# A change to a kernel

A Trainium2 kernel in Tile. Each change is traced through the code before it is run; then its result is given, and at the end why.

## The inputs

From the reference program:

~~~python
D_MODEL = 2048
BATCH = 1
SEQ = 256
DEPTH = 1
DEC_BATCH = 8
DEC_SEQ = 1
PAST_LEN = 2048
PAGE_SIZE = 128
D_A = 512
S5_GROUP = 16
G_A = D_A // S5_GROUP
P_A = 64
D_B = 512
H_B = 8
GM_CHUNK = 128
D_C = 1024
HD_C = 64
H_C = D_C // HD_C
N_C = 128
G_C = 2
K_C = 4
SSD_CHUNK = 128
D_XBC = D_C + 2 * G_C * N_C
D_FF = 5632
K_F = 3
N_IN = D_A + 2 * D_B + D_C + D_XBC + H_C + 3 * D_MODEL
EPS = 1e-6
kernel_name = "hybrid_s5_gmlp_ssd_convffn_step"
_first_inputs = setup_inputs
_narrow_inputs = setup_inputs
~~~

The reference program's inputs, by name, type and shape:

~~~text
x_prompt: float32 [1, 256, 2048]
x_sample: float32 [8, 1, 2048]
c_prompt: float32 [1, 2048]
c_sample: float32 [8, 2048]
state_s5_re: float32 [1, 8, 32, 64]
state_s5_im: float32 [1, 8, 32, 64]
state_ssm: float32 [1, 8, 16, 64, 128]
state_ssd_conv: float32 [1, 8, 3, 1536]
state_ffn_conv: float32 [1, 8, 2, 11264]
w_mod: float32 [1, 2048, 12288]
b_mod: float32 [1, 12288]
g_mix: float32 [1, 2048]
w_in: float32 [1, 2048, 10256]
s5_lam_re: float32 [1, 32, 64]
s5_lam_im: float32 [1, 32, 64]
s5_log_dt: float32 [1, 32]
s5_b_re: float32 [1, 32, 64, 16]
s5_b_im: float32 [1, 32, 64, 16]
s5_c_re: float32 [1, 32, 16, 64]
s5_c_im: float32 [1, 32, 16, 64]
s5_d: float32 [1, 512]
s5_w_glu: float32 [1, 512, 512]
gm_g_v: float32 [1, 512]
gm_w_s: float32 [1, 8, 128, 128]
gm_b_s: float32 [1, 8, 128]
ssd_conv_w: float32 [1, 4, 1536]
ssd_conv_b: float32 [1, 1536]
ssd_dt_bias: float32 [1, 16]
ssd_a_log: float32 [1, 16]
ssd_d: float32 [1, 16]
ssd_g_norm: float32 [1, 1024]
w_pa: float32 [1, 512, 2048]
w_pb: float32 [1, 512, 2048]
w_pc: float32 [1, 1024, 2048]
w_out: float32 [1, 2048, 2048]
g_ffn: float32 [1, 2048]
ffn_w_up: float32 [1, 2048, 11264]
ffn_conv_w: float32 [1, 3, 11264]
ffn_conv_b: float32 [1, 11264]
ffn_w_down: float32 [1, 5632, 2048]
g_final: float32 [2048]
~~~

## The kernel

This version passes the check below. Parts that the changes do not touch are left out, as marked.

~~~python
import math
from collections import deque
import numpy as np
import concourse.bass as bass
import concourse.tile as tile
from concourse import mybir
from concourse.masks import make_identity
F32 = mybir.dt.float32
F32R = mybir.dt.float32r
BF16 = mybir.dt.bfloat16
AF = mybir.ActivationFunctionType
ALU = mybir.AluOpType
AX = mybir.AxisListType
PSUM = bass.MemoryType.PSUM
DRAM = bass.MemoryType.DRAM
P = 128
D = 2048
KD = 16
NP = 256
NB = 8
T = NP + NB
NH = 16
NST = 16
EPS = 1e-6
AHEAD = 3
BRK = None
NFF = 44
NGA = 4
FFP = [(0, 24), (24, 20)]
KSTEPS = [(0, 2), (2, 2), (4, 4), (8, 4), (12, 4)]
PAR = [("b_mod", 96), ("g_mix", 16), ("g_ffn", 16), ("g_final", 16), ("lam_re", 16), ("lam_im", 16),
       ("log_dt", 16), ("s5_d", 4), ("g_v", 4), ("cw", 48), ("cb", 12), ("ssd_d", 8), ("g_norm", 8),
       ("ws00", 4), ("bs0", 4), ("fcw", 264), ("fcb", 88), ("dtb", 1), ("alog", 1)]
PAR_OFF = {}
# ... lines 35 to 38 left out
NPAR = _o
NPAR1 = 112
def _feat(a):
    return np.asarray(a).reshape(-1, P).T
def _pieces(w, kk):
    K, N = w.shape
    a = w.reshape(K // (P * kk), kk, P, N // 256, 256).transpose(3, 0, 2, 1, 4)
    return np.ascontiguousarray(a).reshape(-1, P, kk * 256)
DT = -1
def cuts(s):
    if s == len(KSTEPS) - 1:
        return [[g] for g in (8, 9, 10, 11, DT, 0, 1, 2, 3, 4, 5, 6, 7, *range(12, 12 + NGA))]
    n = 4 // KSTEPS[s][1]
    out = [[DT]]
    for lo, hi in ((0, 6), (6, 12 + NGA)):
        out += [list(range(a, min(a + n, hi))) for a in range(lo, hi, n)]
    return out[1:] + out[:1]
def pack(i):
    f = lambda n: np.asarray(i[n])
    z32 = lambda *s: np.zeros(s, np.float32)
    A = {}
    x = np.concatenate([f("x_prompt")[0], f("x_sample")[:, 0]], 0)
    A["x"] = np.ascontiguousarray(x.reshape(T, 4, 4, P).transpose(1, 3, 2, 0))
    c = np.concatenate([f("c_prompt"), f("c_sample")], 0)
    A["c"] = np.ascontiguousarray(c.reshape(9, KD, P).transpose(2, 1, 0))
    wm = f("w_mod")[0]
    for s, (k0, nk) in enumerate(KSTEPS):
        w2 = wm[:, :4096].reshape(2 * nk, 8 // nk, P, 2, D)
        A[f"w_m{s}"] = np.ascontiguousarray(
            w2[..., P * k0:P * (k0 + nk)].transpose(3, 0, 2, 1, 4)).reshape(2 * 2 * nk, P, 1024)
    A["w_mod2"] = np.ascontiguousarray(
        wm[:, 4096:].reshape(KD, P, 4, 2, 1024).transpose(2, 0, 3, 1, 4)).reshape(128, P, 1024)
    wi = f("w_in")[0]
    ua, ub, vb, z, xbc, dt, ga, gb, gc = np.split(
        wi, np.cumsum([512, 512, 512, 1024, 1536, 16, 2048, 2048]), axis=1)
    wa = np.concatenate([xbc, ua, vb, ub, gb[:, :256 * NGA]], 1)
    dtp = z32(D, P)
    dtp[:, :16] = dt
    for s, (k0, nk) in enumerate(KSTEPS):
        r = slice(P * k0, P * (k0 + nk))
        v = [np.concatenate([dtp[r] if g == DT else wa[r, 256 * g:256 * g + 256] for g in gs], 1)
             for gs in cuts(s)]
        A[f"w_a{s}"] = np.concatenate([a.reshape(nk, P, -1).transpose(1, 0, 2).reshape(-1) for a in v])
    A["w_gb"] = _pieces(gb[:, 256 * NGA:], 4)
    A["w_ga"] = _pieces(ga, 4)
    A["w_gc"] = _pieces(gc, 4)
    A["w_z"] = _pieces(z, 4)
    A["w_glu"] = _pieces(f("s5_w_glu")[0], 4)
    A["w_pa"] = _pieces(f("w_pa")[0], 4)
    A["w_pb"] = _pieces(f("w_pb")[0], 4)
    A["w_pc"] = _pieces(f("w_pc")[0], 4)
    A["w_out"] = _pieces(f("w_out")[0], 4)
    wu = f("ffn_w_up")[0].reshape(D, 2, NFF, P).transpose(0, 2, 1, 3).reshape(D, 2 * NFF * P)
    for n, (p0, np_) in enumerate(FFP):
        A[f"w_up{n}"] = _pieces(wu[:, 256 * p0:256 * (p0 + np_)], 4)
        A[f"w_down{n}"] = _pieces(f("ffn_w_down")[0][P * p0:P * (p0 + np_)], 4)
    st = lambda a: np.asarray(a).reshape(NST, P).T
    par = z32(P, NPAR)
    def put(n, a):
        o, w = PAR_OFF[n]
        par[: a.shape[0], o:o + w] = a
# ... lines 100 to 107 left out
    put("g_v", _feat(f("gm_g_v")[0]))
    put("cw", np.concatenate([_feat(f("ssd_conv_w")[0, k]) for k in range(4)], 1))
    put("cb", _feat(f("ssd_conv_b")[0]))
    put("ssd_d", _feat(np.repeat(f("ssd_d")[0], 64)))
    put("g_norm", _feat(f("ssd_g_norm")[0]))
    put("ws00", _feat(np.repeat(f("gm_w_s")[0, :, 0, 0], 64)))
    put("bs0", _feat(np.repeat(f("gm_b_s")[0, :, 0], 64)))
    put("fcw", np.concatenate([_feat(f("ffn_conv_w")[0, k]) for k in range(3)], 1))
    put("fcb", _feat(f("ffn_conv_b")[0]))
    put("dtb", f("ssd_dt_bias")[0][:, None])
    put("alog", f("ssd_a_log")[0][:, None])
    A["par"] = par
    bbd, cbd = z32(2, 2, 64, NST, 2, 16), z32(2, 2, 64, NST, 2, 16)
    for r, (b, cc) in enumerate((("s5_b_re", "s5_c_re"), ("s5_b_im", "s5_c_im"))):
        bv = f(b)[0].reshape(NST, 2, 64, 16)
# ... lines 123 to 140 left out
OUTS = {"y": (4, P, 4 * T), "s5p": (P, 32), "s5s": (P, 256), "ssm_p": (P, 1024), "ssm_s": (8, P, 1024),
# ... lines 142 to 161 left out
def build(tc, I, O):
    nc = tc.nc
    V, S, G, TE = nc.vector, nc.scalar, nc.gpsimd, nc.tensor
    from contextlib import ExitStack
    es = ExitStack()
    pool = lambda name, bufs, **kw: es.enter_context(tc.tile_pool(name=name, bufs=bufs, **kw))
    cst = pool("cst", 1)
    qp = pool("qp", 24)
    wp = pool("wp", 8)
    rp = pool("rp", 3)
    rm = pool("rm", 7)
    hp = pool("hp", 4)
    pg = pool("pg", 3, space=PSUM)
    pm = pool("pm", 2, space=PSUM)
    dr = pool("dr", 1, space=DRAM)
    uid = [0]
    def nm(s):
        uid[0] += 1
        return f"{s}{uid[0]}"
    def Q(name, dt=F32):
        return qp.tile([P, 4, T], dt, tag="q", name=nm(name))
    def Q1k(name, dt=F32):
        return qp.tile([P, 1024], dt, tag="q", name=nm(name))
    def RM(name):
        return rm.tile([P, 1024], F32, tag="rm", name=nm(name))
    def W(name, shape, dt=F32):
        return wp.tile(shape, dt, tag="w", name=nm(name))
    def PM(name):
        return pm.tile([P, 512], F32, tag="m", name=nm(name))
    def PG():
        return pg.tile([P, 2, 512], F32, tag="g", name=nm("pg"))
    def mult(o, a, b, e=V):
        e.tensor_tensor(o, a, b, op=ALU.mult)
    def add(o, a, b, e=V):
        e.tensor_tensor(o, a, b, op=ALU.add)
    def sub(o, a, b, e=V):
        e.tensor_tensor(o, a, b, op=ALU.subtract)
    def stt(o, a, s, b, op0, op1):
        V.scalar_tensor_tensor(o, a, s, b, op0=op0, op1=op1)
    def ts(o, a, s1, op0, s2=None, op1=None, e=V):
        if s2 is None:
            e.tensor_scalar(o, a, s1, None, op0=op0)
        else:
            e.tensor_scalar(o, a, s1, s2, op0=op0, op1=op1)
    def act(o, a, f, **kw):
        S.activation(o, a, f, **kw)
    def mm(o, l, r, start, stop, **kw):
        TE.matmul(o, l, r, start=start, stop=stop, skip_group_check=True, **kw)
    def newest(e):
        return next(i for i in reversed(nc.cur_bb.bb.instructions) if i.engine == e.engine)
    ident = cst.tile([P, P], F32, name="ident")
    make_identity(nc, ident)
    ones = cst.tile([P, P], F32, name="ones")
    V.memset(ones, 1.0)
    tri = cst.tile([P, P], F32, name="tri")
    G.affine_select(out=tri, in_=ones, compare_op=ALU.is_ge, fill=0.0, base=0,
                    pattern=[[1, 128]], channel_multiplier=-1)
    par = cst.tile([P, NPAR], F32, name="par")
    def pv(n, lo=0, hi=None):
        o, w = PAR_OFF[n]
        return par[:, o + lo:o + (w if hi is None else hi)]
    cT = W("cT", [P, KD, 9])
    nc.sync.dma_start(cT, I["c"])
    x = []
    for j in range(4):
        x.append(Q("x"))
        nc.sync.dma_start(x[j], I["x"][j])
    cs = cst.tile([P, KD, 32], F32, name="cs")
    V.memset(cs, 0.0)
    act(cs[:, :, :9], cT, AF.Silu)
    mod = cst.tile([P, 96, 9], F32, name="mod")
    def load_w(src, kk, n):
        raw = rp.tile([P, kk, n], F32, tag="raw", name=nm("raw"))
        nc.sync.dma_start(raw, src.rearrange("p (k n) -> p k n", k=kk))
        hi = hp.tile([P, kk, n], F32R, tag="hi", name=nm("hi"))
        act(hi, raw, AF.Copy)
        lo = hp.tile([P, kk, n], F32R, tag="lo", name=nm("lo"))
        sub(lo, raw, hi.bitcast(F32))
        return hi, lo
    ahead = deque()
    queue = deque()
    def prefetch(n=AHEAD):
        while queue and len(ahead) <= n:
            ahead.append(load_w(*queue.popleft()))
    def take():
        prefetch()
        return ahead.popleft()
    def gemm_piece(ps, w, X, k0, kk, nt, start, stop, c0=0):
        hi, lo = w
        for j in range(nt):
            c = slice(c0 + 128 * j, c0 + 128 * j + 128)
            for i in range(kk):
                xh, xl = X(k0 + i)
                o = ps[:, j, :T]
                mm(o, hi[:, i, c], xh, start and i == 0, False)
                mm(o, hi[:, i, c], xl, False, False)
                mm(o, lo[:, i, c], xh, False, stop and i == kk - 1)
    def split(hi, lo, t):
        act(hi, t, AF.Copy)
        sub(lo, t, hi.bitcast(F32))
    mod_ps, mod_ev = {}, {}
    def mod_load(s_, nk, sec, i):
        raw = RM("rawm")
        (nc.gpsimd if s_ else nc.sync).dma_start(raw, I[f"w_m{s_}"][2 * nk * sec + i])
        return raw.rearrange("p (k n) -> p k n", k=8 // nk)
    def mod_part(sec, i, nk, raw):
        if sec not in mod_ps:
            mod_ps[sec] = PM("mod"), [0] * 4
        ps, seen = mod_ps[sec]
        for j in range(8 // nk):
            k = 8 // nk * i + j
            c = k % 4
            seen[c] += 1
            mm(ps[32 * c:32 * c + 32, :128 * nk], cs[:, k, :], raw[:, j, :], seen[c] == 1, seen[c] == KD // 4,
               tile_position=(0, 32 * c))
    def mod_fin(sec, k0, n):
        ps, _ = mod_ps.pop(sec)
        ev = W("mev", [P, 512])
        act(ev[:, :n], ps[:, :n], AF.Copy)
        mod_ev[0] = ev
        pt = PM("modT")
        nt = n // 128
        for t in range(nt):
            TE.transpose(pt[:, 128 * t:128 * t + 128], ev[:, 128 * t:128 * t + 128], ident)
        f = 16 * sec + k0
        m = mod[:, f:f + nt, :]
        V.tensor_reduce(m, pt[:, :n].rearrange("p (t g c) -> p t c g", t=nt, g=4)[:, :, :9, :],
                        axis=AX.X, op=ALU.add)
        add(m, m, pv("b_mod", f, f + nt).unsqueeze(2).to_broadcast([P, nt, 9]))
    def mod_gen(s_, k0, nk, depth):
        pp = max(2, nk // 2)
        steps = [(sec, i) for sec in (1, 0) for i in range(0, 2 * nk, pp)]
        got = deque()
        for j in range(len(steps) + depth):
            if j < len(steps):
                sec, i = steps[j]
                got.append([mod_load(s_, nk, sec, i + p_) for p_ in range(pp)])
            if j >= depth:
                sec, i = steps[j - depth]
                for p_, raw in reversed(list(enumerate(got.popleft()))):
                    mod_part(sec, i + p_, nk, raw)
                if i + pp == 2 * nk:
                    with tc.high_priority():
                        mod_fin(sec, k0, 128 * nk)
            yield pp / max(1, nk // 2)
    def mod_sec(sec, depth=1, get=RM, kk=2):
        ps = None
        got = deque()
        ns = KD // kk
        for i in range(ns + depth + 1):
            if i < ns:
                raws = []
                for h in range(2 * kk):
                    raw = get("raws").rearrange("p (c n) -> p c n", c=2)
                    nc.gpsimd.dma_start(
                        raw, I["w_mod2"][((sec - 2) * KD + kk * i) * 2 + h].rearrange("p (c n) -> p c n", c=2))
                    raws.append(raw)
                got.append(raws)
            if depth <= i < ns + depth:
                if i == depth:
                    ps = PM("mods")
                raws = got.popleft()
                for j in range(kk):
                    k = (i - depth) * kk + j
                    for c in range(4):
                        mm(ps[32 * c:32 * c + 32, :], cs[:, k, :], raws[2 * j + c // 2][:, c % 2, :],
                           k == 0, k == KD - 1, tile_position=(0, 32 * c))
            if i == ns + depth - 1:
                ev = W("mev", [P, 512])
                act(ev, ps, AF.Copy)
            if i == ns + depth:
                pt = PM("modT")
                for t in range(4):
                    TE.transpose(pt[:, 128 * t:128 * t + 128], ev[:, 128 * t:128 * t + 128], ident)
                m = mod[:, 16 * sec:16 * sec + 16, :].rearrange("p (c t) b -> p t c b", c=4)
                b = pv("b_mod", 16 * sec, 16 * sec + 16).rearrange("p (c t) -> p t c", c=4)
                add(m, pt.rearrange("p (t c b) -> p t c b", t=4, c=4)[:, :, :, :9],
                    b.unsqueeze(3).to_broadcast([P, 4, 4, 9]))
            yield kk
    def modulate(k0, nk, xq, rstd, gname, s_sh, s_sc, hi, lo):
        sh = mod[:, 16 * s_sh + k0:16 * s_sh + k0 + nk, :]
        sc = mod[:, 16 * s_sc + k0:16 * s_sc + k0 + nk, :]
        j0 = k0 % 4
        js = slice(j0, j0 + nk)
        gs = W("gs", [P, 4, 9])[:, :nk, :]
        stt(gs, sc, 1.0, pv(gname, k0, k0 + nk).unsqueeze(2).to_broadcast([P, nk, 9]),
            ALU.add, ALU.mult)
        d = W("hd", [P, 4, NB])[:, :nk, :]
        for j in range(nk):
            t = W("ht", [P, NP])
            stt(t, xq[:, j0 + j, :NP], gs[:, j, 0:1], rstd[:, :NP], ALU.mult, ALU.mult)
            if j == 0:
                mult(d, xq[:, js, NP:], gs[:, :, 1:])
                mult(d, d, rstd[:, NP:].unsqueeze(1).to_broadcast([P, nk, NB]))
                add(d, d, sh[:, :, 1:])
                act(hi[:, js, NP:], d, AF.Copy)
                sub(lo[:, js, NP:], d, hi[:, js, NP:].bitcast(F32))
            act(hi[:, j0 + j, :NP], t, AF.Identity, bias=sh[:, j, 0:1])
            stt(lo[:, j0 + j, :NP], t, sh[:, j, 0:1], hi[:, j0 + j, :NP].bitcast(F32), ALU.add, ALU.subtract)
    fill = deque()
    credit = [0.0]
    side = deque()
    def pump(us):
        credit[0] += us
        while side:
            try:
                c = next(side[0])
                if c is BRK:
                    break
                credit[0] -= c
            except StopIteration:
                side.popleft()
        while fill and credit[0] > 0:
            try:
                c = next(fill[0])
                if c is BRK:
                    credit[0] = min(credit[0], 0.0)
                else:
                    credit[0] -= c
            except StopIteration:
                fill.popleft()
        if not fill:
            credit[0] = 0.0
    def finish(g, line=None):
        line = fill if line is None else line
        while g in line:
            try:
                next(line[0])
            except StopIteration:
                line.popleft()
    def alone():
        while side:
            yield BRK
    mods = deque()
    mcredit = [0.0]
    def mpump(n):
        mcredit[0] += n
        while mods and mcredit[0] >= 1:
            try:
                mcredit[0] -= next(mods[0])
            except StopIteration:
                mods.popleft()
        if not mods:
            mcredit[0] = 0.0
    def mfinish(g):
        while g in mods:
            try:
                next(mods[0])
            except StopIteration:
                mods.popleft()
    rstd0 = cst.tile([P, T], F32, name="rstd0")
    def sum_tok(pt, sqs, first, last):
        for i, sq in enumerate(sqs):
            for b, t0 in enumerate((0, 128, T - 128)):
                mm(pt[:, b:b + 1], sq[:, t0:t0 + 128], ones[:, :1], first and i == 0 and b == 0,
                   last and i == len(sqs) - 1)
        return pt
    def rstd_tok(pt, PM=PM, n=D):
        w = W("rtk", [P, 4, 3])
        v, y, t, r = (w[:, i, :] for i in range(4))
        ts(v, pt[:, :3], 1.0 / n, ALU.mult, EPS, ALU.add)
        act(y, v, AF.Sqrt)
        V.reciprocal(y, y)
        stt(t, y, -0.5, y, ALU.mult, ALU.mult)
        mult(t, t, v)
        stt(r, t, 1.5, y, ALU.add, ALU.mult)
        dg = W("dg", [P, T])
        act(dg[:, :128], ident, AF.Copy, scale=r[:, 0:1])
        ts(dg[:, 128:NP], ident, r[:, 1:2], ALU.mult)
        ts(dg[:, NP:], ident[:, 120:128], r[:, 2:3], ALU.mult)
        ps = PM("rsb")
        mm(ps[:, :T], ones, dg, True, True)
        return ps[:, :T]
    def first_sq():
        sq = []
        for j in range(4):
            sq.append(Q("sq"))
            act(sq[j], x[j], AF.Square)
            if j:
                add(sq[0], sq[0], sq[j])
        h = sq[0][:, :2, :]
        add(h, h, sq[0][:, 2:, :])
        return [h[:, 0, :], h[:, 1, :]]
    def exp_acc(o, a, n):
        k = W("ek", [P, n])
        r = W("er", [P, n])
        M = 12582912.0
# ... lines 449 to 459 left out
    s5sm = cst.tile([P, 4, 16], F32, name="s5sm")
    mag, th = s5sm[:, 0, :], s5sm[:, 1, :]
    dt5, tmp5 = s5sm[:, 2, :], s5sm[:, 3, :]
    trig = cst.tile([P, 2, 8, 16], F32, name="trig")
    h0s5 = cst.tile([P, 2, 16, NB], F32, name="h0s5")
    s5po = cst.tile([P, 2, 16], F32, name="s5po")
    tabs = {}
    s5t = {}
    def gen_s5_prep():
# ... lines 469 to 481 left out
        M = 12582912.0
# ... lines 483 to 507 left out
        a_r = cst.tile([P, 16], F32, name="a_r")
        a_i = cst.tile([P, 16], F32, name="a_i")
# ... lines 510 to 569 left out
    def gen_s5(ua):
        bbT, cT5 = s5t["bbT"], s5t["cT"]
        a_r, a_i = s5t["a"]
        hd = cst.tile([P, 2, 16, NB], F32, name="hds5")
# ... lines 574 to 585 left out
        def read_in(p):
            u, o = divmod(2 * p, 4)
            bus[p] = []
            for r in range(2):
                pb = PG()
                for s in range(2):
                    k = 32 * (o + s)
                    mm(pb[:, s, :T], bbT[k:k + 32, r, u, :], ua[k:k + 32, u, :], True, True, tile_position=(k, 0))
                bu = W("s5b", [P, 2, T])
                act(bu, pb[:, :, :T], AF.Copy)
                bus[p].append(bu)
# ... lines 597 to 613 left out
        ini = cst.tile([P, 6, 2], F32, name="s5ini")
# ... lines 615 to 668 left out
        hi, lo = Q("s5h", F32R), Q("s5l", F32R)
# ... lines 670 to 684 left out
    def gen_gm(ub, vb):
# ... lines 686 to 700 left out
        pt = sum_tok(PM("vss"), [s0], True, True)
        yield BRK
        ps = rstd_tok(pt, n=512)
        rs = W("rstd", [P, T])
        act(rs, ps, AF.Copy)
        yield 2
        for k in range(4):
            stt(vb[:, k, :], vb[:, k, :], pv("g_v", k, k + 1), rs, ALU.mult, ALU.mult)
        nc.gpsimd.dma_start(O["vn"].rearrange("p (k b) -> p k b", k=4), vb[:, :, NP:])
        yield 1.4
# ... lines 711 to 715 left out
        for k in range(4):
            ts(d[:, k, :], vb[:, k, NP:], pv("ws00", k, k + 1), ALU.mult, pv("bs0", k, k + 1), ALU.add)
        mult(ub[:, :, NP:], ub[:, :, NP:], d)
        for c in range(2):
            pt = PM("vT")
            for k in range(4):
                TE.transpose(pt[:, 128 * k:128 * k + 128], vb[:, k, 128 * c:128 * c + 128], ident)
            vT = W("vT", [P, 512])
            act(vT, pt, AF.Copy)
            yield BRK
            po = PM("gms")
            pov = po.rearrange("p (k i) -> p k i", k=4)
            for h in range(8):
                o = 64 * (h % 2)
                mm(pov[o:o + 64, h // 2, :], vT[:, 64 * h:64 * h + 64], w3[:, h, :], True, True,
                   tile_position=(0, o))
            yield BRK
            t = W("gmt", [P, 4, 128])
            add(t, pov, bs)
            u = ub[:, :, 128 * c:128 * c + 128]
            mult(u, u, t)
            yield 1.3
        oh, ol = Q("obh", F32R), Q("obl", F32R)
        oA["b"] = (oh, ol)
        split(oh, ol, ub)
        yield 1.2
    xsb = {}
    def gen_dt(dtr):
        na = W("na", [16, 128])
        act(na[:, :1], pv("alog")[:16], AF.Exp)
        ts(na, ones[:16, :], na[:, :1], ALU.mult, -1.0, ALU.mult)
        X_ = W("dx", [16, T])
        act(X_, dtr[:16, :], AF.Identity, bias=pv("dtb")[:16])
        yield BRK
        pt = PM("dtT")
        for c, t0 in enumerate((0, 128, T - 128)):
            TE.transpose(pt[:, 16 * c:16 * c + 16], X_[:, t0:t0 + 128], ident[:16, :16])
        mm(pt[:, 48:64], na, ident[:16, :16], True, True)
        xt = W("dxt", [P, 64])
        act(xt, pt[:, :64], AF.Copy)
        yield 0.5
        yield BRK
        x_, nb = xt[:, :48], xt[:, 48:]
        tk = cst.tile([P, 5, 16], F32, name="tk")
        dt = tk[:, :3, :].rearrange("p c h -> p (c h)")
        w = W("dsp", [P, 5, 48])
        e, s, s2, p, da = (w[:, i, :] for i in range(5))
        ts(e, x_, -1.0, ALU.mult)
        V.tensor_tensor(e, e, x_, op=ALU.min)
        act(e, e, AF.Exp)
        ts(s, e, 2.0, ALU.add)
        V.reciprocal(s, s)
        mult(s, s, e)
        mult(s2, s, s)
        ts(p, s2, 1.0 / 17, ALU.mult)
        for k in (15, 13, 11, 9, 7, 5, 3):
            stt(p, p, 1.0 / k, s2, ALU.add, ALU.mult)
        stt(p, p, 1.0, s, ALU.add, ALU.mult)
        ts(x_, x_, 0.0, ALU.max)
        stt(dt, p, 2.0, x_, ALU.mult, ALU.add)
        mult(da.rearrange("p (c h) -> p c h", c=3), tk[:, :3, :], nb.unsqueeze(1).to_broadcast([P, 3, 16]))
        yield 3.5
        yield BRK
        yield BRK
        pt = PM("dtc")
        mm(pt[:, :32], tri, da[:, :32], True, True)
        for i, v in enumerate((dt, da)):
            mm(pt[:16, 32 + 8 * i:40 + 8 * i], v[:, 32:], ident[:, 120:], True, True)
        for c in range(2):
            mm(pt[:16, 128 + 128 * c:256 + 128 * c], da[:, 16 * c:16 * c + 16], tri, True, True)
        yield BRK
        act(tk[:, 3:, :], pt[:, :32].rearrange("p (c h) -> p c h", c=2), AF.Copy)
        csum = W("csum", [16, NP])
        act(csum, pt[:16, 128:384], AF.Copy)
        dd = cst.tile([16, 2, NB], F32, name="dd")
        act(dd[:, 0, :], pt[:16, 32:40], AF.Copy)
        act(dd[:, 1, :], pt[:16, 40:48], AF.Exp)
        csd = dr.tile([2, 16, 128], F32, name="csd")
        nc.gpsimd.dma_start(csd.rearrange("c h t -> h c t"), csum.rearrange("h (c t) -> h c t", c=2))
        xsb.update(tk=tk, csd=csd, dd=dd)
        yield 0.3
    def gen_conv(raws):
        scb = W("scb", [P, 12, 3, NB])
        nc.sync.dma_start(scb, I["scb"])
# ... lines 800 to 826 left out
    def gen_ssd():
# ... lines 828 to 832 left out
        CB = W("CB", [P, 2, 2, 128])
        cg = [(c, g, slice(128 * c, 128 * c + 128), slice(256 * c + 128 * g, 256 * c + 128 * g + 128))
              for c in range(2) for g in range(2)]
        pt = PM("Bt")
# ... lines 837 to 841 left out
        pt = PM("CB")
# ... lines 843 to 850 left out
        for c in range(2):
# ... lines 852 to 867 left out
            for g in range(2):
# ... lines 869 to 881 left out
                L = Q1k("L").rearrange("p (h i) -> p h i", h=8)
# ... lines 883 to 919 left out
    def gen_ssd_dec():
# ... lines 921 to 931 left out
        dx = cst.tile([P, 8, 2, NB], F32, name="dx")
# ... lines 933 to 936 left out
        pt = PM("bcT")
# ... lines 938 to 943 left out
        bd = dr.tile([4, 1024], F32, name="bcd")
        nc.gpsimd.dma_start(bd.rearrange("x (b n) -> (x b) n", b=NB), bct)
        BC = []
# ... lines 947 to 950 left out
        yd = cst.tile([P, 8, NB], F32, name="yd")
# ... lines 952 to 975 left out
        for hf in range(2):
            dec = yv[hf][:, :, NP:]
            mult(dec, xsb[hf][:, :, NP:], pv("ssd_d", 4 * hf, 4 * hf + 4).unsqueeze(2).to_broadcast([P, 4, NB]))
            add(dec, dec, yd[:, 4 * hf:4 * hf + 4, :])
        yield 0.5
    def gen_ssd_out(z):
        yv = xsb["yv"]
        s2 = W("css2", [P, 2, T])
        for hf in range(2):
            mult(yv[hf], yv[hf], z[hf])
            yield 1.2
            sq = Q("csq")
            act(sq, yv[hf], AF.Square)
            if hf:
                add(s2, s2, sq[:, :2, :])
                add(s2, s2, sq[:, 2:, :])
            else:
                add(s2, sq[:, :2, :], sq[:, 2:, :])
        s1 = s2[:, 0, :]
        add(s1, s1, s2[:, 1, :])
        yield 2.4
        yield BRK
        pt = sum_tok(PM("css"), [s1], True, True)
        yield BRK
        ps = rstd_tok(pt, n=1024)
        rs = W("rstd", [P, T])
        act(rs, ps, AF.Copy)
        yield 2
        oh, ol = [], []
        for hf in range(2):
            a, b = Q("och", F32R), Q("ocl", F32R)
            oh.append(a)
            ol.append(b)
            for j in range(4):
                f = 4 * hf + j
                stt(yv[hf][:, j, :], yv[hf][:, j, :], pv("g_norm", f, f + 1), rs, ALU.mult, ALU.mult)
            split(a, b, yv[hf])
            yield 2.6
        oA["c"] = (oh, ol)
    XH, XL, acc = [], [], []
    Xk = lambda k: (XH[k // 4][:, k % 4, :], XL[k // 4][:, k % 4, :])
    acc_dt = cst.tile([P, T], F32, name="accdt")
    for s_, (k0, nk) in enumerate(KSTEPS):
        o = 0
        for i, gs in enumerate(cuts(s_)):
            n = 128 if gs == [DT] else 256 * len(gs)
            queue.append((I[f"w_a{s_}"][o:o + P * nk * n].rearrange("(p n) -> p n", p=P), nk, n))
            o += P * nk * n
    LEAD = 3
    def lead_order(n):
        m = KD // 4
        return [g * m + q for q in range(m) for g in range(LEAD)] + list(range(LEAD * m, n))
    def stream(name, nk):
        for i in lead_order(I[name].shape[0]) if name == "w_up0" else range(I[name].shape[0]):
            queue.append((I[name][i], nk, 256))
    for name in ("w_gb", "w_pb", "w_ga", "w_pa", "w_z", "w_gc", "w_pc", "w_out", "w_up0", "w_down0", "w_up1", "w_down1"):
        stream(name, 4)
    def DEPTH(s_):
        nk = KSTEPS[s_][1]
        return 4 * nk if s_ == 0 else (4, 4, 1)[nk // 2]
    def step_mods(s_):
        k0, nk = KSTEPS[s_]
        return mod_gen(s_, k0, nk, DEPTH(s_))
    def step_h(s_):
        k0, nk = KSTEPS[s_]
        q = k0 // 4
        if q == len(XH):
            XH.append(Q("xh", F32R))
            XL.append(Q("xl", F32R))
        with tc.high_priority():
            modulate(k0, nk, x[q], rstd0, "g_mix", 0, 1, XH[q], XL[q])
    wps = PG()
    wsrc = cst.tile([P, 256], BF16, name="wsrc")
    V.memset(wsrc, 0.0)
    def warm(n, src=None):
        for _ in range(n):
            if src is None:
                mm(wps[:, 0, :256], wsrc[:, :128], wsrc, True, True)
            else:
                mm(wps[:32, 0, :256], ident[:, :32], src, True, True)
    n0 = KSTEPS[0][1]
    first = [(sec, i) for sec in (1, 0) for i in range(2 * n0)]
    got = []
    def load_first(n):
        for sec, i in first[len(got):len(got) + n]:
            got.append(mod_load(0, n0, sec, i))
    load_first(3)
    nc.sync.dma_start(par[:, :NPAR1], I["par"][:, :NPAR1])
# ... lines 1064 to 1068 left out
    for n, (sec, i) in enumerate(first):
# ... lines 1070 to 1074 left out
        if n == 3:
            rs0 = rstd_tok(pt0, pgm)
            scale = newest(S)
        mod_part(sec, i, n0, got[n])
        if i == 2 * n0 - 1:
            with tc.issue_after(scale), tc.high_priority():
                if n == 3:
                    act(rstd0, rs0, AF.Copy)
                mod_fin(sec, KSTEPS[0][0], 128 * n0)
        if n == 2:
            pt0 = sum_tok(pgm("sst"), sq0, True, True)
        if n < 7:
            warm(5)
# ... lines 1088 to 1093 left out
    NS = len(KSTEPS)
    for s_, (k0, nk) in enumerate(KSTEPS):
        nxt = None
        if s_ + 1 < NS:
            nxt = step_mods(s_ + 1)
            mods.append(nxt)
            if s_ == 0:
                prefetch()
                mpump(DEPTH(1))
        if s_ == 1:
            nc.sync.dma_start(par[:, NPAR1:], I["par"][:, NPAR1:])
        if k0 == 4:
            fill.append(g_prep)
        if k0 == 8:
            fill.append(g_tab)
        if s_ == NS - 1:
            finish(g_tab)
        for g, first, o in [(g, i == 0, 256 * i) for gs in cuts(s_) for i, g in enumerate(gs)]:
            ps = PG()
            if first:
                w = take()
            if g == DT:
                gemm_piece(ps, w, Xk, k0, nk, 1, True, True)
                dst, src = acc_dt, ps[:, 0, :T]
            else:
                gemm_piece(ps, w, Xk, k0, nk, 2, True, True, o)
                if g // 2 == len(acc):
                    acc.append(Q("acc"))
                dst, src = acc[g // 2][:, 2 * (g % 2):2 * (g % 2) + 2, :], ps[:, :, :T]
            if s_ == 0:
                act(dst, src, AF.Copy)
            else:
                add(dst, dst, src)
            if s_ == NS - 1 and g >= 12:
                act(dst, dst, AF.Sigmoid)
            if s_ == NS - 1:
                if g == 11:
                    g_gm = gen_gm(acc[5], acc[4])
                    side.append(g_gm)
                if g == DT:
                    side.append(gen_dt(acc_dt))
                if g == 5:
                    fill.append(gen_conv(acc[:3]))
            pump(0.3 * nk)
            mpump(0.8 if KSTEPS[min(s_ + 1, NS - 1)][1] > 1 else 0.8 / 2)
            if nxt and nxt not in mods:
                step_h(s_ + 1)
                nxt = None
        if nxt:
            mfinish(nxt)
            step_h(s_ + 1)
    MS = (1, RM, 2) if 2 == 2 else (2, RM, 1)
    mgt, msh, msf, mgf = mod_sec(2, *MS), mod_sec(3, *MS), mod_sec(4, *MS), mod_sec(5, 5, Q1k, 1)
    mods.extend([mgt, msh, msf])
    def project(name, X, nk, ngr, epi, pace, mpace=0.0, lead=0):
        npc = nk // 4
        if lead:
            pss = [PG() for _ in range(lead)]
            for p_ in range(npc):
                for g in range(lead):
                    gemm_piece(pss[g], take(), X, 4 * p_, 4, 2, p_ == 0, p_ == npc - 1)
                    mpump(mpace)
                    if p_ == npc - 1:
                        epi(g, pss[g][:, :, :T])
        for g in range(lead, ngr):
            ps = PG()
            for p_ in range(npc):
                gemm_piece(ps, take(), X, 4 * p_, 4, 2, p_ == 0, p_ == npc - 1)
                pump(pace)
                mpump(mpace)
            epi(g, ps[:, :, :T])
    def gates(name, pace, mp, sl=(), ngr=8):
        sl = list(sl)
        def epi(g, src):
            if g % 2 == 0:
                sl.append(Q("gate"))
            act(sl[-1][:, 2 * (g % 2):2 * (g % 2) + 2, :], src, AF.Sigmoid)
        project(name, Xk, KD, ngr, epi, pace, mp)
        return sl
    g_s5, g_ssd = gen_s5(acc[3]), gen_ssd()
    zs = []
    g_so = gen_ssd_out(zs)
    fill.extend([alone(), g_s5, g_ssd, gen_ssd_dec(), g_so])
    PACE = 2.2
    gb = gates("w_gb", PACE, 0.5, acc[6:], 8 - NGA)
    finish(g_gm, side)
    obh, obl = oA["b"]
    def epi_b(g, src):
        v = gb[g // 2][:, 2 * (g % 2):2 * (g % 2) + 2, :]
        mult(v, v, src)
    project("w_pb", lambda k: (obh[:, k, :], obl[:, k, :]), 4, 8, epi_b, PACE, 0.5)
    ga = gates("w_ga", PACE, 0.5)
    finish(g_s5)
    oah, oal = oA["a"]
    def epi_a(g, src):
        c = slice(2 * (g % 2), 2 * (g % 2) + 2)
        v = ga[g // 2][:, c, :]
        mult(v, v, src)
        add(gb[g // 2][:, c, :], gb[g // 2][:, c, :], v)
    project("w_pa", lambda k: (oah[:, k, :], oal[:, k, :]), 4, 8, epi_a, PACE, 0.5)
    def epi_z(g, src):
        if g % 2 == 0:
            zs.append(Q("z"))
        act(zs[-1][:, 2 * (g % 2):2 * (g % 2) + 2, :], src, AF.Silu)
    project("w_z", Xk, KD, 4, epi_z, PACE, 0.5)
    gc = gates("w_gc", PACE, 0.0)
    finish(g_so)
    och, ocl = oA["c"]
    MH = [Q("mh", F32R) for _ in range(4)]
    ML = [Q("ml", F32R) for _ in range(4)]
    def epi_c(g, src):
        c = slice(2 * (g % 2), 2 * (g % 2) + 2)
        v, s = gc[g // 2][:, c, :], gb[g // 2][:, c, :]
        mult(v, v, src)
        add(v, v, s)
        split(MH[g // 2][:, c, :], ML[g // 2][:, c, :], v)
    project("w_pc", lambda k: (och[k // 4][:, k % 4, :], ocl[k // 4][:, k % 4, :]), 8, 8, epi_c, 0, 0.4)
    mfinish(mgt)
    x1 = [Q("x1") for _ in range(4)]
    for j in range(4):
        nc.sync.dma_start(x1[j], I["x"][j])
    def residual(g, src, xt, s_gt, ssq, scale=None):
        c0 = 2 * (g % 2)
        v = xt[g // 2]
        gt = mod[:, 16 * s_gt + 2 * g:16 * s_gt + 2 * g + 2, :]
        end = ssq is not None and g == 7
        for js in ((0, 1), (1, 2)) if end else ((0, 2),):
            j0, n = js[0], js[1] - js[0]
            for j in range(*js):
                stt(v[:, c0 + j, :NP], src[:, j, :NP], gt[:, j, 0:1], v[:, c0 + j, :NP], ALU.mult, ALU.add)
            d = W("rd", [P, 2, NB])[:, :n, :]
            mult(d, src[:, slice(*js), NP:], gt[:, slice(*js), 1:])
            w = v[:, c0 + j0:c0 + j0 + n, :]
            add(w[:, :, NP:], w[:, :, NP:], d)
            if ssq is None:
                continue
            if g == 0:
                act(ssq, w, AF.Square)
            else:
                t = W("rsq", [P, 2, T])[:, :n, :]
                act(t, w, AF.Square)
                if not end:
                    add(ssq, ssq, t)
                elif j0 == 0:
                    t0 = t
                else:
                    add(t, t, t0)
                    sum_tok(sst[0], [t[:, 0, :]], False, True)
            if scale and not end:
                for j in range(*js):
                    f = 2 * g + j
                    act(v[:, c0 + j, :], v[:, c0 + j, :], AF.Copy, scale=pv(scale, f, f + 1))
        if ssq is not None and g == 6:
            add(ssq[:, 0, :], ssq[:, 0, :], ssq[:, 1, :])
            sst[0] = sum_tok(PM("sst"), [ssq[:, 0, :]], True, False)
    sst = {}
    ssq1 = W("ssq1", [P, 2, T])
    def epi_o(g, src):
        if g == 5:
            mods.append(mgf)
        residual(g, src, x1, 2, ssq1)
    project("w_out", lambda k: (MH[k // 4][:, k % 4, :], ML[k // 4][:, k % 4, :]), KD, 8, epi_o, 0, 0.3)
    mfinish(msf)
    mpump(8)
    with tc.high_priority():
        rstd1 = rstd_tok(sst[0])
    mpump(0)
    HH = [Q("hh", F32R) for _ in range(4)]
    HL = [Q("hl", F32R) for _ in range(4)]
    for q in range(4):
      with tc.high_priority():
        modulate(4 * q, 4, x1[q], rstd1, "g_ffn", 3, 4, HH[q], HL[q])
    AH, AL = {}, {}
    fst = {}
    def epi_up(g, src):
        s, i = g // 11, g % 11
        if i == 0:
            fb = RM("fb")[:, :352].rearrange("p (a i d b) -> p a i d b", a=2, i=11, d=2)
            nc.gpsimd.dma_start(fb, I["fcb_st"][s])
            nc.gpsimd.dma_start(O["fcb_o"][s], fb)
            fst[0] = fb
            fst[1] = RM("ut")[:, :220].rearrange("p (a i t) -> p a i t", a=2, i=11)
        fb, ut = fst[0], fst[1]
        act(ut[:, :, i, :], src[:, :, NP - 2:], AF.Copy)
        cv = W("fcv", [P, 2, T])
        for j in range(2):
            f = NFF * j + g
            w = lambda k: pv("fcw", 88 * k + f, 88 * k + f + 1)
            act(cv[:, j, :], src[:, j, :], AF.Identity, bias=pv("fcb", f, f + 1), scale=w(2))
            for d in (1, 2):
                stt(cv[:, j, d:NP], src[:, j, 0:NP - d], w(2 - d), cv[:, j, d:NP], ALU.mult, ALU.add)
                stt(cv[:, j, NP:], fb[:, j, i, 2 - d, :], w(2 - d), cv[:, j, NP:], ALU.mult, ALU.add)
        a = W("fa", [P, T])
        act(a, cv[:, 0, :], AF.Silu)
        mult(a, a, cv[:, 1, :])
        if g % 4 == 0:
            AH[g // 4], AL[g // 4] = Q("fh", F32R), Q("fl", F32R)
        split(AH[g // 4][:, g % 4, :], AL[g // 4][:, g % 4, :], a)
        if i == 10:
            nc.gpsimd.dma_start(O["utail"][s], ut)
    Hk = lambda k: (HH[k // 4][:, k % 4, :], HL[k // 4][:, k % 4, :])
    ssq2 = W("ssq2", [P, 2, T])
    for part, (p0, np_) in enumerate(FFP):
        project(f"w_up{part}", Hk, KD, np_, lambda g, src: epi_up(g + p0, src), 0, 0.2,
                LEAD if part == 0 else 0)
        mfinish(mgf)
        last = part == len(FFP) - 1
        def epi_d(g, src):
            residual(g, src, x1, 5, ssq2 if last else None, "g_final" if last else None)
        project(f"w_down{part}",
                lambda k: (AH[(k + p0) // 4][:, k % 4, :], AL[(k + p0) // 4][:, k % 4, :]), np_, 8, epi_d, 0)
    wps = PG()
    with tc.issue_after(newest(TE)):
        for _ in range(12):
            mm(wps[:, 0, :256], wsrc[:, :128], wsrc, True, True)
    rs = rstd_tok(sst[0])
    rsb = W("rsb", [P, T])
    act(rsb, rs, AF.Copy)
    def final(q, js, r, e, lone=False):
        v = x1[q][:, js, :]
        n = v.shape[1]
        if lone:
            for j in range(js.start, js.stop):
                stt(x1[q][:, j, :], x1[q][:, j, :], pv("g_final", 4 * q + j, 4 * q + j + 1), r, ALU.mult, ALU.mult)
        else:
            mult(v, v, r.unsqueeze(1).to_broadcast([P, n, T]), e=e)
        nc.sync.dma_start(O["y"][q].rearrange("p (j t) -> p j t", j=4)[:, js, :], v)
    h0, h1 = slice(0, 2), slice(2, 4)
    final(0, h0, rs, V)
    final(1, h0, rsb, G)
# ... lines 1324 to 1327 left out
    final(3, h0, rs, V)
    final(3, h1, rs, V, True)
    es.close()
def kernel(**inputs):
    import concourse.bacc as _bacc
    from concourse.bass_utils import run_bass_kernel_spmd as _run
    A = pack(inputs)
    nc = _bacc.Bacc("TRN2", target_bir_lowering=False, num_devices=1)
    I = {n: nc.dram_tensor(f"in_{n}", a.shape, mybir.dt.from_np(a.dtype), kind="ExternalInput").ap()
         for n, a in A.items()}
    O = {n: nc.dram_tensor(f"out_{n}", s, F32, kind="ExternalOutput").ap() for n, s in OUTS.items()}
    with tile.TileContext(nc) as tc:
        build(tc, I, O)
    r = _run(nc, [{f"in_{n}": a for n, a in A.items()}], core_ids=[0])
    return unpack({n: r.results[0][f"out_{n}"] for n in O})
~~~

## The check

Each version is built for the chip and then run in the instruction-level simulator with its race detector on. The run must end, and the outputs must be finite and agree with the reference within bounds. A version can fail by a data race, a semaphore race, a deadlock, NaN or inf, wrong values, a read of memory that it has not written, or a refusal by the build. The simulator fills memory that was never written with NaN and refuses most reads of bytes that still belong to an earlier tile. Tile gives a tile its slot at its first write; tiles of one tag take their slots in the order in which the code first writes them, while other ready work may be reordered; a deadlock over slots is found when the kernel is built.

## Change 1, to the kernel above

~~~diff
--- before.py
+++ after.py
@@ -72,11 +72,9 @@
     ua, ub, vb, z, xbc, dt, ga, gb, gc = np.split(
         wi, np.cumsum([512, 512, 512, 1024, 1536, 16, 2048, 2048]), axis=1)
     wa = np.concatenate([xbc, ua, vb, ub, gb[:, :256 * NGA]], 1)
-    dtp = z32(D, P)
-    dtp[:, :16] = dt
     for s, (k0, nk) in enumerate(KSTEPS):
         r = slice(P * k0, P * (k0 + nk))
-        v = [np.concatenate([dtp[r] if g == DT else wa[r, 256 * g:256 * g + 256] for g in gs], 1)
+        v = [np.concatenate([dt[r] if g == DT else wa[r, 256 * g:256 * g + 256] for g in gs], 1)
              for gs in cuts(s)]
         A[f"w_a{s}"] = np.concatenate([a.reshape(nk, P, -1).transpose(1, 0, 2).reshape(-1) for a in v])
     A["w_gb"] = _pieces(gb[:, 256 * NGA:], 4)
@@ -233,6 +231,10 @@
     def load_w(src, kk, n):
         raw = rp.tile([P, kk, n], F32, tag="raw", name=nm("raw"))
         nc.sync.dma_start(raw, src.rearrange("p (k n) -> p k n", k=kk))
+        if n == 16:
+            both = hp.tile([P, kk, 2 * n], F32R, tag="hi", name=nm("hi"))
+            split(both[:, :, :n], both[:, :, n:], raw)
+            return both
         hi = hp.tile([P, kk, n], F32R, tag="hi", name=nm("hi"))
         act(hi, raw, AF.Copy)
         lo = hp.tile([P, kk, n], F32R, tag="lo", name=nm("lo"))
@@ -252,7 +254,7 @@
             c = slice(c0 + 128 * j, c0 + 128 * j + 128)
             for i in range(kk):
                 xh, xl = X(k0 + i)
-                o = ps[:, j, :T]
+                o = ps[j][:, 0, :T] if isinstance(ps, list) else ps[:, j, :T]
                 mm(o, hi[:, i, c], xh, start and i == 0, False)
                 mm(o, hi[:, i, c], xl, False, False)
                 mm(o, lo[:, i, c], xh, False, stop and i == kk - 1)
@@ -741,15 +743,17 @@
         yield 1.2
     xsb = {}
     def gen_dt(dtr):
+        sel = W("sel", [32, 16])
+        add(sel, ident[:32, :16], ident[:32, 16:32])
         na = W("na", [16, 128])
         act(na[:, :1], pv("alog")[:16], AF.Exp)
         ts(na, ones[:16, :], na[:, :1], ALU.mult, -1.0, ALU.mult)
-        X_ = W("dx", [16, T])
-        act(X_, dtr[:16, :], AF.Identity, bias=pv("dtb")[:16])
+        X_ = W("dx", [32, T])
+        act(X_, dtr, AF.Identity, bias=pv("dtb")[:32])
         yield BRK
         pt = PM("dtT")
         for c, t0 in enumerate((0, 128, T - 128)):
-            TE.transpose(pt[:, 16 * c:16 * c + 16], X_[:, t0:t0 + 128], ident[:16, :16])
+            mm(pt[:, 16 * c:16 * c + 16], X_[:, t0:t0 + 128], sel, True, True)
         mm(pt[:, 48:64], na, ident[:16, :16], True, True)
         xt = W("dxt", [P, 64])
         act(xt, pt[:, :64], AF.Copy)
@@ -1014,11 +1018,11 @@
         oA["c"] = (oh, ol)
     XH, XL, acc = [], [], []
     Xk = lambda k: (XH[k // 4][:, k % 4, :], XL[k // 4][:, k % 4, :])
-    acc_dt = cst.tile([P, T], F32, name="accdt")
+    acc_dt = cst.tile([32, T], F32, name="accdt")
     for s_, (k0, nk) in enumerate(KSTEPS):
         o = 0
         for i, gs in enumerate(cuts(s_)):
-            n = 128 if gs == [DT] else 256 * len(gs)
+            n = 16 if gs == [DT] else 256 * len(gs)
             queue.append((I[f"w_a{s_}"][o:o + P * nk * n].rearrange("(p n) -> p n", p=P), nk, n))
             o += P * nk * n
     LEAD = 3
@@ -1113,8 +1117,9 @@
             if first:
                 w = take()
             if g == DT:
-                gemm_piece(ps, w, Xk, k0, nk, 1, True, True)
-                dst, src = acc_dt, ps[:, 0, :T]
+                for j in range(2 * nk):
+                    mm(ps[:32, 0, :T], w[:, j // 2, :], Xk(k0 + j // 2)[j % 2], j == 0, j == 2 * nk - 1)
+                dst, src = acc_dt, ps[:32, 0, :T]
             else:
                 gemm_piece(ps, w, Xk, k0, nk, 2, True, True, o)
                 if g // 2 == len(acc):
@@ -1142,10 +1147,9 @@
         if nxt:
             mfinish(nxt)
             step_h(s_ + 1)
-    MS = (1, RM, 2) if 2 == 2 else (2, RM, 1)
-    mgt, msh, msf, mgf = mod_sec(2, *MS), mod_sec(3, *MS), mod_sec(4, *MS), mod_sec(5, 5, Q1k, 1)
+    mgt, msh, msf, mgf = mod_sec(2), mod_sec(3), mod_sec(4), mod_sec(5, 2, Q1k)
     mods.extend([mgt, msh, msf])
-    def project(name, X, nk, ngr, epi, pace, mpace=0.0, lead=0):
+    def project(name, X, nk, ngr, epi, pace, mpace=0.0, lead=0, apart=False):
         npc = nk // 4
         if lead:
             pss = [PG() for _ in range(lead)]
@@ -1155,13 +1159,19 @@
                     mpump(mpace)
                     if p_ == npc - 1:
                         epi(g, pss[g][:, :, :T])
-        for g in range(lead, ngr):
+        for g in range(lead, ngr - apart):
             ps = PG()
             for p_ in range(npc):
                 gemm_piece(ps, take(), X, 4 * p_, 4, 2, p_ == 0, p_ == npc - 1)
                 pump(pace)
                 mpump(mpace)
             epi(g, ps[:, :, :T])
+        if apart:
+            pss = [PG(), PG()]
+            for p_ in range(npc):
+                gemm_piece(pss, take(), X, 4 * p_, 4, 2, p_ == 0, p_ == npc - 1)
+                mpump(mpace)
+            epi(ngr - 1, [p[:, 0:1, :T] for p in pss])
     def gates(name, pace, mp, sl=(), ngr=8):
         sl = list(sl)
         def epi(g, src):
@@ -1174,7 +1184,7 @@
     zs = []
     g_so = gen_ssd_out(zs)
     fill.extend([alone(), g_s5, g_ssd, gen_ssd_dec(), g_so])
-    PACE = 2.2
+    PACE, PACE2 = 2.2, 2.9
     gb = gates("w_gb", PACE, 0.5, acc[6:], 8 - NGA)
     finish(g_gm, side)
     obh, obl = oA["b"]
@@ -1190,13 +1200,13 @@
         v = ga[g // 2][:, c, :]
         mult(v, v, src)
         add(gb[g // 2][:, c, :], gb[g // 2][:, c, :], v)
-    project("w_pa", lambda k: (oah[:, k, :], oal[:, k, :]), 4, 8, epi_a, PACE, 0.5)
+    project("w_pa", lambda k: (oah[:, k, :], oal[:, k, :]), 4, 8, epi_a, PACE2, 0.5)
     def epi_z(g, src):
         if g % 2 == 0:
             zs.append(Q("z"))
         act(zs[-1][:, 2 * (g % 2):2 * (g % 2) + 2, :], src, AF.Silu)
-    project("w_z", Xk, KD, 4, epi_z, PACE, 0.5)
-    gc = gates("w_gc", PACE, 0.0)
+    project("w_z", Xk, KD, 4, epi_z, PACE2, 0.5)
+    gc = gates("w_gc", PACE2, 0.0)
     finish(g_so)
     och, ocl = oA["c"]
     MH = [Q("mh", F32R) for _ in range(4)]
@@ -1219,10 +1229,11 @@
         end = ssq is not None and g == 7
         for js in ((0, 1), (1, 2)) if end else ((0, 2),):
             j0, n = js[0], js[1] - js[0]
+            s_ = src[j0] if end else src
             for j in range(*js):
-                stt(v[:, c0 + j, :NP], src[:, j, :NP], gt[:, j, 0:1], v[:, c0 + j, :NP], ALU.mult, ALU.add)
+                stt(v[:, c0 + j, :NP], s_[:, j - j0, :NP], gt[:, j, 0:1], v[:, c0 + j, :NP], ALU.mult, ALU.add)
             d = W("rd", [P, 2, NB])[:, :n, :]
-            mult(d, src[:, slice(*js), NP:], gt[:, slice(*js), 1:])
+            mult(d, s_[:, :, NP:], gt[:, slice(*js), 1:])
             w = v[:, c0 + j0:c0 + j0 + n, :]
             add(w[:, :, NP:], w[:, :, NP:], d)
             if ssq is None:
@@ -1232,13 +1243,10 @@
             else:
                 t = W("rsq", [P, 2, T])[:, :n, :]
                 act(t, w, AF.Square)
-                if not end:
+                if end:
+                    sum_tok(sst[0], [t[:, 0, :]], False, j0 == 1)
+                else:
                     add(ssq, ssq, t)
-                elif j0 == 0:
-                    t0 = t
-                else:
-                    add(t, t, t0)
-                    sum_tok(sst[0], [t[:, 0, :]], False, True)
             if scale and not end:
                 for j in range(*js):
                     f = 2 * g + j
@@ -1251,13 +1259,15 @@
     def epi_o(g, src):
         if g == 5:
             mods.append(mgf)
+        if g == 7:
+            mfinish(msf)
+            mpump(2)
         residual(g, src, x1, 2, ssq1)
-    project("w_out", lambda k: (MH[k // 4][:, k % 4, :], ML[k // 4][:, k % 4, :]), KD, 8, epi_o, 0, 0.3)
-    mfinish(msf)
-    mpump(8)
+    project("w_out", lambda k: (MH[k // 4][:, k % 4, :], ML[k // 4][:, k % 4, :]), KD, 8, epi_o, 0, 0.3, apart=True)
+    mpump(4)
     with tc.high_priority():
         rstd1 = rstd_tok(sst[0])
-    mpump(0)
+    mpump(2)
     HH = [Q("hh", F32R) for _ in range(4)]
     HL = [Q("hl", F32R) for _ in range(4)]
     for q in range(4):
@@ -1301,7 +1311,7 @@
         def epi_d(g, src):
             residual(g, src, x1, 5, ssq2 if last else None, "g_final" if last else None)
         project(f"w_down{part}",
-                lambda k: (AH[(k + p0) // 4][:, k % 4, :], AL[(k + p0) // 4][:, k % 4, :]), np_, 8, epi_d, 0)
+                lambda k: (AH[(k + p0) // 4][:, k % 4, :], AL[(k + p0) // 4][:, k % 4, :]), np_, 8, epi_d, 0, apart=last)
     wps = PG()
     with tc.issue_after(newest(TE)):
         for _ in range(12):
~~~

### Trace

1. Hunks in order.
- `pack`: drops `dtp`; the DT piece of `w_a{s}` has 16 columns.
- `load_w`: `n == 16` gives one F32R tile `both` [P,kk,32], tag "hi" of `hp`.
- `gemm_piece`: accepts a list of PSUM tiles, bank 0 of each.
- `gen_dt`: new `sel` [32,16] (tag "w"), `X_` on 32 partitions, matmuls replace transposes into `pt` (tag "m").
- `acc_dt` [32,T]; queue width 16.
- DT matmuls write `ps[:32, 0, :T]`.
- `mgf` gets depth 2, kk 2 (tag "q"); `project` gains `apart` (two "g" tiles).
- `PACE2 = 2.9` for `w_pa`, `w_z`, `w_gc`.
- `residual`: list `src`, two `sum_tok` calls on `sst[0]`.
- `mfinish(msf)` moves into `epi_o`; pumps 2, 4, 2; `apart` for `w_out` and the last `w_down`.

2. Do the DRAM offsets agree? `pack` lays each cut out as P × nk × width, and the queue advances `o += P * nk * n`; both walk `cuts`. For s=0 (nk=2) DT is last and takes 128·2·16 = 4096 elements. For s=4 it is cut 4, at o = 4·128·4·256 = 524288, and the next cut starts 8192 later on both sides. The views match.

3. `both`: ScalarE writes `[:, :, :16]`, then `sub` reads it as F32 and writes `[:, :, 16:]`. All 32 columns of each k-row are written before `w[:, j // 2, :]` is read. `split` is defined after `load_w` but before the first `prefetch()` runs. Each queue entry still takes one "hi" slot and "lo" takes one fewer, so `hp` demand does not rise.

4. DT matmuls, nk=2: j=0 (row 0, xh, start), j=1 (row 0, xl), j=2 (row 1, xh), j=3 (row 1, xl, stop). Partitions 0-15 get hi·(xh+xl), partitions 16-31 get lo·(xh+xl). T=264 fits one bank. Is a float32r matmul with 32 output partitions legal? The Trainium skill, "PSUM — Partial Sum Buffer", says float32r matmuls force all four column groups and that the cleared region follows the quadrants written. The output starts at partition 0, so its position fits a full-width tile. Both operands are F32R, written by `act`, `sub` and `stt`. Whether the builder demands 128 columns, the Trainium skill does not say; a small doubt remains. The evacuation reads only `ps[:32]`, all of it written.

5. `gen_dt`: both inputs of `add(sel, ...)` start at partition 0, and sel[r,c] = 1 for r=c or r=c+16. `X_.T @ sel` is [128,16] and adds the hi and lo rows. Is the bias counted twice? `par = z32(P, NPAR)` and `put("dtb", ...)` fills rows 0-15 only, so rows 16-31 add 0; `par[:, NPAR1:]` is loaded on all partitions at s_=1. The four matmuls each have `start=True`, write disjoint columns 0-63 and never accumulate, so cleared bits do no harm. All take operands from partition 0, one row position. `sel` holds one of 8 "w" slots across a single `BRK`, and its readers need only `X_` and `pt`.

6. `apart`: `ngr - apart` = 7, and group 7 takes 4 pieces for `w_out` and 5 for `w_down1`, so the `take()` count is unchanged. j=0 goes to `pss[0]`, j=1 to `pss[1]`, each with `start` at p_=0, i=0. "g" has 3 slots: group 6 plus two. `pss[1]` waits for group 5's slot, freed by an epilogue written earlier. The later `wps = PG()` takes group 6's slot.

7. `residual`: `end` needs `ssq` and g=7, which happens for `w_out` and the last `w_down`, exactly the two `apart` calls. `w_down0` has `ssq=None` and a plain `src`. With `end`, `s_` is [P,1,T], `j - j0` = 0, and `s_[:, :, NP:]` is [P,1,8] like `d`. Otherwise j0=0 and n=2 as before. `sst[0]` is started once at g=6, b=0; columns 1 and 2 overwrite on clear bits, and both g=7 calls add with `start` false. Other "m" matmuls hit the other slot's bank, so the bits survive. The sum covers all 16 feature tiles.

8. "m" slots (2). Mod credit up to the end of `w_out`: 8+4+16+4+8+0+6.4+9.6 = 56. Each step costs 2 and each of the three sections has 10 steps, so about 28 steps have run and `msf` is at i=8 with its `ps` live. First writes come in this order:
- `msf` ps, then `sst` (g=6).
- `msf` pt, which needs ps freed by `act(ev, ps, AF.Copy)`.
- `mgf` ps at i=2, reached in `mpump(4)`, which needs pt freed by `add(m, ...)`.
- `rsb`, which needs `sst` freed by `ts(v, pt[:, :3], ...)` after the g=7 sums.

None of these releases waits on a later tile. A drift of one step in the credit keeps `mgf` ps ahead of `rsb` or puts it behind, where it takes pt's slot. Section 4 is complete before `modulate` through `mfinish(msf)`, and section 5 before `w_down0` through `mfinish(mgf)`.

9. `mgf` indices: k = 2(i−2)+j spans 0..15, and the source index is (48 + 2i)·2 + h, at most 127 of 128. "q" slots (24): four tiles per step. After `mpump(2)`, i=3 leaves load groups 2 and 3 live: x1 4 + 8 + HH/HL 8 = 20. In `w_up0`, steps fall near pieces 5, 15, 25 and 35. At piece 35 the count is 4 + 8 + AH/AL 4 + load groups 6 and 7 (8) = 24. AH[2]/AL[2] at piece 36 ask for two more. Deadlock? Group 6's matmuls are written later, but they need only their landed tiles, `cs` and the held `ps`. They are ready work that may be reordered, and they free four slots. The wait resolves.

10. `PACE2`: `gen_ssd_out` reads `z[hf]` with no guard. `z[0]` is complete after `w_pa` plus 8 pieces of `w_z`, 16·2.9 = 46.4 credits (35.2 before), and `z[1]` after 69.6 (52.8 before). If `g_ssd` and `gen_ssd_dec` ran out sooner, the result would be an index error at build or a read of an unwritten half of `z`. Their yields are left out, so the total cannot be formed. The printed lines show that both stand ahead of `g_so` in `fill`, and that each `BRK` cuts positive credit to 0, which limits the advance. The "q" and "w" use inside them is also unseen. No fault follows from the printed code.

11. Weighing: no certain fault appears. The possible ones, in rank order: an early start of `g_so` under the faster pace (unseen lines), a builder rule on the 32-column float32r matmul, and a slot cycle from the shifted interleave. The riskiest new access that can be traced is `mm(pt[:, 16 * c:16 * c + 16], X_[:, t0:t0 + 128], sel, True, True)` over 32 partitions. It is closed by `act(dst, src, AF.Copy)` writing all 32 rows of `acc_dt` at s_=0, and by the zero rows from `par = z32(P, NPAR)`. The version is expected to pass.

Verdict before the run: it passes the check (chance of passing: 68 in 100).

### Result

The version passed the check. It also gave the right result on a Trainium2 chip.

## Why change 1 passed

A near version deadlocked:

~~~text
DeadlockException: Deadlock detected!
Tile mh1655_11866 (needed by I-11867, InstActivation from kernel.py::207) is waiting for a slot of tag 'q' of pool 'qp' (bufs=24); all of that tag's slots are held by fh1514_10713, fh1564_11121, fh1638_11729, fl1515_10714, fl1565_11122, fl1639_11730, hh1436_10250, hh1437_10251, hh1438_10252, hh1439_10253, hl1440_10254, hl1441_10255, hl1442_10256, hl1443_10257, raws1607_11480, raws1608_11482, raws1629_11666, raws1630_11668, raws1653_11854, raws1654_11856, x11222_8806, x11223_8807, x11224_8808, x11225_8809.
[cut]
~~~

From that version to this one (the hunks that bear on the fault; 15 others are left out):

~~~diff
--- before.py
+++ after.py
@@ -305,15 +307,8 @@
                         mod_fin(sec, k0, 128 * nk)
             yield pp / max(1, nk // 2)
-    def split_c():
-        h = W("ch", [P, KD, 9], F32R)
-        act(h, cs[:, :, :9], AF.Copy)
-        sub(cs[:, :, 16:25].bitcast(F32R), cs[:, :, :9], h.bitcast(F32))
-        act(cs[:, :, :9].bitcast(F32R), h, AF.Copy)
-    def mod_sec(sec, depth=1, get=RM, kk=2, two=False):
+    def mod_sec(sec, depth=1, get=RM, kk=2):
         ps = None
-        got, parts = deque(), deque()
+        got = deque()
         ns = KD // kk
-        if two:
-            depth += 1
         for i in range(ns + depth + 1):
             if i < ns:
@@ -328,22 +323,10 @@
                 if i == depth:
                     ps = PM("mods")
-                for_pe = parts.popleft() if two else [(r,) for r in got.popleft()]
+                raws = got.popleft()
                 for j in range(kk):
                     k = (i - depth) * kk + j
-                    n = len(for_pe[0])
-                    for q in range(n):
-                        for c in range(4):
-                            w = for_pe[2 * j + c // 2][q][:, c % 2, :]
-                            l = cs[:, k, :].bitcast(F32R) if two else cs[:, k, :]
-                            mm(ps[32 * c:32 * c + 32, :], l, w, k == 0 and q == 0, k == KD - 1 and q == n - 1,
-                               tile_position=(0, 32 * c))
-            if two and depth - 1 <= i < ns + depth - 1:
-                parts.append([])
-                for raw in got.popleft():
-                    hi = Q1k("mh", F32R).rearrange("p (c n) -> p c n", c=2)
-                    act(hi, raw, AF.Copy)
-                    lo = raw.bitcast(F32R)
-                    sub(lo, raw, hi.bitcast(F32))
-                    parts[-1].append((hi, lo))
+                    for c in range(4):
+                        mm(ps[32 * c:32 * c + 32, :], cs[:, k, :], raws[2 * j + c // 2][:, c % 2, :],
+                           k == 0, k == KD - 1, tile_position=(0, 32 * c))
             if i == ns + depth - 1:
                 ev = W("mev", [P, 512])
@@ -1164,11 +1148,7 @@
             mfinish(nxt)
             step_h(s_ + 1)
-    def then_split(g):
-        yield from g
-        split_c()
-    mgt, msh, msf = then_split(mod_sec(2)), mod_sec(3, two=True), mod_sec(4, two=True)
-    mgf = mod_sec(5, 2, Q1k, 1, two=True)
+    mgt, msh, msf, mgf = mod_sec(2), mod_sec(3), mod_sec(4), mod_sec(5, 2, Q1k)
     mods.extend([mgt, msh, msf])
-    def project(name, X, nk, ngr, epi, pace, mpace=0.0, lead=0):
+    def project(name, X, nk, ngr, epi, pace, mpace=0.0, lead=0, apart=False):
         npc = nk // 4
         if lead:
~~~

The tightest place is tag "q" (`qp = pool("qp", 24)`) during `w_up0`. x1 (4) and HH/HL (8) stay live, and the `fh`/`fl` tiles keep arriving and are held until `w_down0`. `mgf` draws from the same tag through `Q1k`.

`mod_sec(5, 2, Q1k)` keeps this safe. The matmuls read `raws[2 * j + c // 2]` directly. A load group's four slots are freed by matmuls that need only the landed tiles, `cs` and the held `ps`, and no new "q" slot. The last loads (i=7) are written near piece 35, at 4 + 8 + 4 + 8 = 24. The next `fh`/`fl` pair waits only for group 6's matmuls, which are ready work.

The near version freed a raw only after a split into `hi = Q1k("mh", F32R)`, a further "q" tile. With kk=1 its loads also ran on later into `w_up0`. Its message lists 6 `fh`/`fl`, 8 `hh`/`hl`, 6 `raws` and 4 x1 tiles, 24 in all, while `mh1655_11866` waits. The raws needed `mh` first. The rest are freed no earlier than `w_down0`: it reads `fh`/`fl`, `w_up1` reads HH/HL again, and x1 lasts to the end. The `residual` of `w_down0` reads section 5 of `mod`, which `mgf` must finish first.

The rule is the check's: a slot is given at first write, in code order per tag, and such a cycle stops the build, so no program exists. The count comes from the code.

The trace in hindsight. Step 9 decided it: it counted "q" to 24 and showed that the raws' readers need no new "q" slot.

Step 3 holds. The earlier kernel's DT entry took one "hi" and one "lo" tile and now takes one "hi" tile; only that entry drops a "lo".

Step 10 rested on left-out yields of `gen_ssd` and `gen_ssd_dec`. Step 4 left a builder rule open. Step 11 ranked the slot cycle last, though it is the fault the near version shows.

The result settles these doubts: the 32-partition float32r matmul builds and gave right values on the chip, `g_so` did not start early, and no slot cycle forms.

To carry over. When a change moves a generator's depth, step size or pacing on a tag shared with long-lived tiles, count the live tiles at the fullest point. Then check that whatever frees a slot does not itself need a new tile of that tag first.
